# Hybrid attention and convolution block with a routed 32-expert feed-forward

A Trainium2 kernel in raw Bass, and a series of changes to it. Each change is traced through the code, then its result is given.

The kernel normalizes the input, runs attention and gated convolution branches with weights split into a high and a low part, and adds their merged result to the residual. It then routes each token to 4 of 32 experts and handles each expert as a chunk of 64 slots: `gather` collects token rows with a one-hot matmul, `wide` applies the up, gate and down weights, and `scatter` adds the weighted result into PSUM banks 0 to 3. The sync engine streams expert weights through eight `ring` slots, six loads per expert, and experts that overflow their chunk are served by a further loop of `nov` turns. Banks 4 to 7 and regions of `work` are reused from expert to expert. Every hand-over between the engines is a semaphore count that rises through the whole kernel, such as `weights_used`, `xe_ready`, `aT_ready`, `ysb_ready` and `scattered`.

## The inputs

The reference program's inputs, by name, type and shape:

~~~text
x: float32 [1, 256, 1024]
g_mix: float32 [1, 1024]
w_in: float32 [1, 1024, 6656]
b_in: float32 [1, 6656]
sinks: float32 [1, 16]
w_conv: float32 [1, 3, 1024]
w_attn_o: float32 [1, 1024, 1024]
w_conv_o: float32 [1, 1024, 1024]
w_out: float32 [1, 1024, 1024]
g_ffn: float32 [1, 1024]
w_router: float32 [1, 1024, 32]
b_router: float32 [1, 32]
w_gate: float32 [1, 32, 1024, 1024]
b_gate: float32 [1, 32, 1024]
w_up: float32 [1, 32, 1024, 1024]
b_up: float32 [1, 32, 1024]
w_down: float32 [1, 32, 1024, 1024]
b_down: float32 [1, 32, 1024]
g_final: float32 [1024]
~~~

## The kernel

This version passes the check below. Parts that the changes do not touch are left out, as marked.

~~~python
from contextlib import ExitStack
import concourse.bass as bass
import numpy as np
from concourse import mybir
F32 = mybir.dt.float32
F32R = mybir.dt.float32r
BF16 = mybir.dt.bfloat16
I32 = mybir.dt.int32
U32 = mybir.dt.uint32
ALU = mybir.AluOpType
ACT = mybir.ActivationFunctionType
AX = mybir.AxisListType
P = 128
D = 1024
KB = D // P
T = 256
TT = T // P
HD = 64
NQ = D // HD
NKV = NQ // 4
NE = 32
TOPK = 4
EPS = 1e-5
LIMIT, ALPHA = 7.0, 1.702
CW = 64
CAP = 64
NJ = T * TOPK // CAP - 1
NK = T // CAP - 1
NEVER = 999.0
MASKED = -3.0e38
PW = 256
NIN = 6 * NKV + 2
NP1 = NIN + 12
RING1 = 3
RUN = 4
RUNS = KB // RUN
RING = 32 // RUN
AREAS = RUN // 2
PHYS = [2, 3, 4, 5, 1, 0, 6, 7]
EP = 3 * RUNS
UNROLL = 4
# ... lines 42 to 45 left out
C_IOTA = 768
C_COS, C_SIN = 832, 1088
C_COL = 1344
C_UP = 1346
C_SEL = 1410
C_W = 1442
# ... lines 52 to 72 left out
    def __init__(self, eng, sem):
        self.eng, self.sem, self.n, self.base = eng, sem, 0, 0
    def link(self, ins):
        ins.then_inc(self.sem, 1)
        self.n += 1
        self.eng.wait_ge(self.sem, self.base + self.n)
    def begin_loop(self, i, per_turn):
        self.at, self.per_turn, self.before = self.n, per_turn, self.base
        self.base = self.before + i * per_turn
    def end_loop(self, turns):
        assert self.n - self.at == self.per_turn, (self.n - self.at, self.per_turn)
        self.base = self.before
        self.n = self.at + self.per_turn * turns
def hybrid_block(nc, A, out):
    ctx = ExitStack()
    with ctx:
        def sb(name, shape, dt=F32):
            return ctx.enter_context(nc.sbuf_tensor(name, shape, dt))
        def sem(name):
            return ctx.enter_context(nc.semaphore(name))
# ... lines 93 to 114 left out
        G = sb("G", [P, TT, CW], BF16)
# ... lines 116 to 122 left out
        psum = ctx.enter_context(nc.psum_tensor("psum", [P, 8, 512], F32))
        def slot(s):
            return ring[:, s // AREAS, (s % AREAS) * KB * PW:(s % AREAS + 1) * KB * PW]
        def parts(name, at, shape):
            return nc.alloc_sbuf_tensor_at(name, shape, F32R, offset=at)
        def at_slot(s):
            return ring_at + s * KB * PW * 4
        hH, hL = parts("hH", at_slot(3), [P, KB, T]), parts("hL", at_slot(4), [P, KB, T])
        zH, zL = parts("zH", at_slot(5), [P, KB, T]), parts("zL", at_slot(6), [P, KB, T])
        aH, aL = parts("aH", at_slot(7), [P, KB, T]), parts("aL", at_slot(8), [P, KB, T])
        wH, wL = (parts("wH", at_slot(12), [P, 2, 2, KB, P]),
                  parts("wL", at_slot(14), [P, 2, 2, KB, P]))
        mH, mL = parts("mH", mt_at, [P, KB, T]), parts("mL", normed_at, [P, KB, T])
        ga = slot(9).rearrange("p (k t) -> p k t", k=KB)
        gc = slot(10).rearrange("p (k t) -> p k t", k=KB)
        kz = slot(11).rearrange("p (g h t) -> p g h t", g=NKV, h=2)
        h2k = h2b.rearrange("p a t (k i) -> p a (t k) i", k=KB)
        ph1 = nc.alloc_sbuf_tensor_at("ph1", [P, 3072], F32, offset=ph1_at)
        kT = ph1[:, 0:512].rearrange("p (b t) -> p b t", b=2)
        V = ph1[:, 512:1024].rearrange("p (a c) -> p a c", a=TT)
        vcur = ph1[:, 1024:1152].rearrange("p (a c) -> p a c", a=TT)
        q = ph1[:, 1152:1664].rearrange("p (b t) -> p b t", b=2)
        sm = work[:, 0:1536]
        pT = work[:, 1536:3072].rearrange("p (n q) -> p n q", q=P)
        raw = work[:, 3072:3584].rearrange("p (b t) -> p b t", b=2)
        swp = work[:, 3584:4096].rearrange("p (b t) -> p b t", b=2)
        ccs = ph1[:, 1664:2176].rearrange("p (b t) -> p b t", b=2)
        u = work[:, 4096:4096 + 2 * (T + 2)].rearrange("p (b t) -> p b t", b=2)
        ycv = ph1[:, 2176:2688].rearrange("p (b t) -> p b t", b=2)
        xT = work[:, 0:2048].rearrange("p (k t) -> p k t", k=KB)
        squares = [work[:, at:at + PW] for at in (2048, 2304, 3584, 3840, 4096, 4352, 4608, 4864)]
        Gw = work[:, 0:256].rearrange("p (t h c) -> p t h c", t=TT, h=2)
        S = work[:, 256:512]
        xe = work[:, 512:1024].rearrange("p (k c) -> p k c", k=KB)
        gm = work[:, 1024:1536]
        sg = work[:, 1536:2048]
        uc = work[:, 2048:2560]
        act = work[:, 2560:3072]
        act_runs = act.rearrange("p (h i r) -> p h i r", i=P, r=RUN)
        aT = work[:, 3072:3584].rearrange("p (k c) -> p k c", k=KB)
        bdn = normed[0:NE, 0, :]
        bias = work[0:3 * NE, 0:2048].rearrange("p (m n) -> p m n", m=2)
        ysb = work[:, 3584:4096]
        ysq = work[:, 1024:3072].rearrange("p (b n) -> p b n", b=2 * TT)
        onehot = work[:, 4096:4352].rearrange("p (t k e) -> p t k e", t=TT, k=TOPK)
        lg = work[:, 4352:4416].rearrange("p (t e) -> p t e", t=TT)
        top8 = work[:, 4416:4432].rearrange("p (t k) -> p t k", t=TT)
        topf = work[:, 4432:4448].rearrange("p (t k) -> p t k", t=TT)
        topw = work[:, 4448:4456].rearrange("p (t k) -> p t k", t=TT)
        tops = work[:, 4456:4458]
        topi = sb("topi", [P, TT, 8], U32)
        more = work[:, 4608:4608 + NK * NE]
        bv = ph1[:, 2688:2688 + PW]
        wT = sb("wT", [NE, T])
        Gr = work[:, 4712:4840].rearrange("p (t c) -> p t c", t=TT)
        slot_r = work[:, 4840:4904]
        posT = work[0:NE, 4096:4096 + T]
        ovF = work[0:NE, 4360:4360 + NK]
        ovn, ovo = work[0:NE, 4372:4373], work[0:NE, 4373:4374]
        ovE, ovK, ovR = (work[0:NE, 4380 + n * NJ:4380 + (n + 1) * NJ] for n in range(3))
        posO = work[:, 4608:4608 + TT * NJ].rearrange("p (t j) -> p t j", t=TT)
        wgtO = work[:, 4608 + 2 * NJ:4608 + 4 * NJ].rearrange("p (t j) -> p t j", t=TT)
        eid = sb("eid", [1, NJ], I32)
        ident, tri, ones = cst[:, C_ID:C_ID + P], cst[:, C_TRI:C_TRI + P], cst[:, C_ONE:C_ONE + P]
        iota = cst[:, C_IOTA:C_IOTA + CW]
        count_up = cst[:, C_UP:C_UP + CW]
        g1T, bT, wcT, g2T = parT[:, 0:8], parT[:, 8:60], parT[:, 60:84], parT[:, 84:92]
        piece_full = [sem(f"piece_full{s}") for s in range(RING1)]
        slot_full = [sem(f"slot_full{s}") for s in range(RING)]
        weights_used = sem("weights_used")
        x_in, par_in, cst_in, small_in = sem("x_in"), sem("par_in"), sem("cst_in"), sem("small_in")
        picked, pick_ready = sem("picked"), sem("pick_ready")
        bias_in, bias_cut, bias_rest = sem("bias_in"), sem("bias_cut"), sem("bias_rest")
        dve_step, act_step, pool_step = sem("dve_step"), sem("act_step"), sem("pool_step")
        ssq_ready, ms_ready, rstd_ready, normed_ready = (sem("ssq_ready"), sem("ms_ready"), sem("rstd_ready"),
                                                         sem("normed_ready"))
        par_turned, par_ready, x_turned, hT_ready = sem("par_turned"), sem("par_ready"), sem("x_turned"), sem("hT_ready")
        blocks_done = sem("blocks_done")
        wH_ready = sem("wH_ready")
        wL0_ready, wL1_ready = sem("wL0_ready"), sem("wL1_ready")
        hH_ready, zH_ready, zL_ready, aH_ready = sem("hH_ready"), sem("zH_ready"), sem("zL_ready"), sem("aH_ready")
        msum_ready, mH_ready = sem("msum_ready"), sem("mH_ready")
        raw_ready, kz_ready = sem("raw_ready"), sem("kz_ready")
        rotated = sem("rotated")
        bank6_read = sem("bank6_read")
        cc_ready, u_ready, vcur_ready = sem("cc_ready"), sem("u_ready"), sem("vcur_ready")
# ... lines 209 to 219 left out
        nov_ready, wgt_ready, wT_turned, wT_ready = (sem("nov_ready"), sem("wgt_ready"), sem("wT_turned"),
                                                     sem("wT_ready"))
        G_ready, Gw_ready, gathered, xe_ready = sem("G_ready"), sem("Gw_ready"), sem("gathered"), sem("xe_ready")
        gmin_ready, sig_ready, act_ready = sem("gmin_ready"), sem("sig_ready"), sem("act_ready")
        act_turned, aT_ready, S_turned, S_ready, ysb_ready, scattered = (
            sem("act_turned"), sem("aT_ready"), sem("S_turned"), sem("S_ready"), sem("ysb_ready"), sem("scattered"))
        ov_pe, ov_dve = sem("ov_pe"), sem("ov_dve")
        bdn_in = sem("bdn_in")
        gfin_in, x2g_ready, out_done = sem("gfin_in"), sem("x2g_ready"), sem("out_done")
        out_ready = [sem(f"out_ready{t}") for t in range(TT)]
        def pieces(w):
            return w.rearrange("(k p) n -> p k n", p=P)
# ... lines 232 to 234 left out
        KCOL, VCOL = D // PW, D // PW + 1
        first = (D + 512) // PW
        CB, CC, CX, GA, GC = (first + 4 * n for n in range(5))
        body_cols = [0, CC, CX, CB, GA, GC]
        def phys(r):
            return PHYS[r]
        block = ctx.enter_context(nc.Block())
        @block.sync
        def _(sp):
            def load1(s, src):
                sp.dma_start(slot(s).rearrange("p (k n) -> p k n", k=KB), src).then_inc(piece_full[s], 16)
            sp.dma_start(xres[:, :, :], A["x"][0].rearrange("(t p) d -> p t d", p=P)).then_inc(x_in, 16)
            load1(0, w_in[:, :, KCOL * PW:(KCOL + 1) * PW])
            load1(1, w_in[:, :, VCOL * PW:(VCOL + 1) * PW])
            load1(2, w_in[:, :, 0:PW])
            def slot_split(n):
                sp.wait_ge(wL0_ready, n + (1 - RING1))
                sp.wait_ge(wL1_ready, n + (1 - RING1))
            ahead = [(0, 1), (0, 2), (0, 3), (0, 4), (0, 5), (1, 0)]
            with sp.Fori(0, NKV - 1) as i:
                for at, (later, c) in enumerate(ahead):
                    slot_split(i * 6 + (3 + at))
                    load1((3 + at) % RING1, w_in[:, :, bass.ds(i * PW + (body_cols[c] + later) * PW, PW)])
            n = NIN - 5
            tail = [w_in[:, :, (body_cols[c] + NKV - 1) * PW:(body_cols[c] + NKV) * PW] for c in range(1, 6)]
            tail += [w[:, :, i * PW:(i + 1) * PW] for i in range(NKV) for w in (w_co, w_ao)]
            tail += [w_o[:, :, i * PW:(i + 1) * PW] for i in range(NKV)]
            for nth, src in enumerate(tail):
                if nth == 7:
                    sp.wait_ge(o_ready, NKV)
                    for m, name in enumerate(("b_up", "b_gate")):
                        for part in range(3):
                            sp.dma_start(bias[part * NE:(part + 1) * NE, m, :], A[name][0]).then_inc(bias_in, 16)
                slot_split(n)
                load1(n % RING1, src)
                n += 1
            def load_expert(e, c, wait):
                for r in range(EP):
                    s = phys((c * EP + r) % RING)
                    wait(r, s)
                    src = experts[r // RUNS][bass.ds(e, 1), :, r % RUNS, :, :]
                    sp.dma_start(ring[:, s, :], src.rearrange("a p r n -> p (a r n)")).then_inc(slot_full[s], 16)
            def expert_turn(it, first):
                for c in range(UNROLL):
                    def wait(r, s):
                        p = c * EP + r
                        if not (first and p < RING):
                            sp.wait_ge(weights_used, it * (UNROLL * EP) + (p + 1 - RING))
                        else:
                            for area in range(s * AREAS, (s + 1) * AREAS):
                                if area < RING1:
                                    slot_split(max(n for n in range(NP1) if n % RING1 == area) + RING1)
                                elif area < 12:
                                    sp.wait_ge(blocks_done, 2 * (NIN + 2 * NKV))
                                    sp.wait_ge(merged_ready, NKV)
                                else:
                                    sp.wait_ge(blocks_done, 2 * NP1)
                    load_expert(it * UNROLL + c, c, wait)
            expert_turn(0, True)
            with sp.Fori(1, NE // UNROLL) as it:
                expert_turn(it, False)
            sp.wait_ge(nov_ready, 1)
            nov = sp.value_load(novt[0:1, 0:1], min_val=0, max_val=NJ)
            with sp.If(nov > 0):
                sp.wait_ge(ov_dve, 3)
                with sp.Fori(0, nov) as j:
                    sp.wait_ge(ysb_ready, j + NE)
                    e = sp.value_load(eid[0:1, bass.ds(j, 1)], min_val=0, max_val=NE - 1)
                    load_expert(e, 0, lambda r, s: None)
            for t in range(TT):
                sp.wait_ge(out_ready[t], 1)
                sp.dma_start(out[0, t * P:(t + 1) * P, :], normed[:, t, :]).then_inc(out_done, 16)
            sp.wait_ge(out_done, 16 * TT)
        @block.tensor
        def _(pe):
            def bank(b, lo=0, n=512):
                return psum[:, b, lo:lo + n]
            def project_T(b, n, par, src):
                high, low = src
                for m in range(2):
                    pe.wait_ge((wL0_ready, wL1_ready)[m], n + 1)
                    for k in range(KB):
                        for w, x in ((wH, low), (wH, high), (wL, high)):
                            mm = pe.matmul(bank(b, m * T, T), w[:, par, m, k, :], x[:, k, :],
                                           start=(k == 0 and x is low), stop=(k == KB - 1 and w is wL))
                    mm.then_inc(blocks_done, 1)
            def project(b, n, par, src):
                high, low = src
                pe.wait_ge(wL0_ready, n + 1)
                pe.wait_ge(wL1_ready, n + 1)
                for t in range(TT):
                    for k in range(KB):
                        for x, w in ((low, wH), (high, wH), (high, wL)):
                            mm = pe.matmul(bank(b, t * PW, PW).rearrange("p (m n) -> p m n", m=2),
                                           x[:, k, t * P:(t + 1) * P], w[:, par, :, k, :],
                                           start=(k == 0 and x is low), stop=(k == KB - 1 and w is wL))
                mm.then_inc(blocks_done, 2)
            def turn_normed(done):
                for k in range(KB):
                    for t in range(TT):
                        tr = pe.transpose(bank(3 + k // 2, (k % 2) * T + t * P, P), normed[:, t, k * P:(k + 1) * P], ident)
                    if k % 2:
                        tr.then_inc(done, 1)
            pe.wait_ge(cst_in, 16)
            pe.wait_ge(par_in, 64)
            pe.transpose(bank(7, 0, 92), params[:, :], ident[0:92, 0:92]).then_inc(par_turned, 1)
            pe.wait_ge(normed_ready, 2)
            turn_normed(x_turned)
            pe.wait_ge(par_ready, 1)
# ... lines 344 to 387 left out
            for i in range(NKV):
                for src in ((zH, zL), (aH, aL)):
                    if n >= NIN + 3:
                        pe.wait_ge(branch_read, n - NIN - 2)
                    if i == 0 and src[0] is zH:
                        pe.wait_ge(zL_ready, NKV)
                    elif i == 0:
# ... lines 395 to 397 left out
            def turn_x1(i):
                pe.wait_ge(x1_ready, i + 1)
                if i == 3:
                    pe.wait_ge(xT_ready, 1)
                for k in range(2):
                    for t in range(TT):
                        at = i * PW + k * P
                        tr = pe.transpose(bank(3 + i % 3, k * T + t * P, P), xres[:, t, at:at + P], ident)
                tr.then_inc(x1_turned, 1)
            def route(i):
                pe.wait_ge(xT_ready, i + 1)
                for k in range(2 * i, 2 * i + 2):
                    for t in range(TT):
                        mm = pe.matmul(bank(7 - t, 0, NE), xT[:, k, t * P:(t + 1) * P], wr[:, k, :],
                                       start=(k == 0), stop=(k == KB - 1))
                if i == NKV - 1:
                    mm.then_inc(logits_ready, 1)
# ... lines 415 to 434 left out
            def gather(nth):
                pe.wait_ge(G_ready, nth + 1)
                for k in range(KB):
                    for t in range(TT):
                        for part in range(3):
                            mm = pe.matmul(bank(6, k * CW, CW), h2b[:, part, t, k * P:(k + 1) * P], G[:, t, :],
                                           start=(t == 0 and part == 0), stop=(t == TT - 1 and part == 2))
                mm.then_inc(gathered, 1)
            def spread_r(nth, b=7):
                pe.wait_ge(Gr_ready, nth + 1)
                for t in range(TT):
                    mm = pe.matmul(bank(b, 256, CW), ones, Gr[:, t, :], start=(t == 0), stop=(t == TT - 1))
                mm.then_inc(slot_r_done, 1)
            def wide(b, src, c, first_r, uses, bias_of):
                if bias_of is not None:
                    for h in range(2):
                        pe.matmul(psum[64 * h:64 * h + 64, b, :], chosen[:, :], bias3[:, bias_of, h * 512:(h + 1) * 512],
                                  start=True, stop=False, tile_position=(0, 64 * h))
                for r in range(first_r, first_r + RUNS):
                    s = phys((c * EP + r) % RING)
                    pe.wait_ge(slot_full[s], uses(c * EP + r))
                    w = ring[:, s, :].rearrange("p (k n) -> p k n", k=RUN)
                    for k2 in range(RUN):
                        k = RUN * (r % RUNS) + k2
                        for h in range(2):
                            mm = pe.matmul(psum[64 * h:64 * h + 64, b, :], src[:, k, :], w[:, k2, h * 512:(h + 1) * 512],
                                           start=(bias_of is None and k == 0), stop=(k == KB - 1),
                                           tile_position=(0, 64 * h))
                    mm.then_inc(weights_used, 1)
            def scatter(nth, chunk):
                pe.wait_ge(ysb_ready, chunk)
                pe.wait_ge(S_ready, chunk)
                for t in range(TT):
                    for h in range(2):
                        pe.matmul(bank(2 * t + h), S[64 * h:64 * h + 64, t * P:(t + 1) * P],
                                  ysb[64 * h:64 * h + 64, :], start=False, stop=False, skip_group_check=True,
                                  tile_position=(64 * h, 0)).then_inc(scattered, 1)
            def turn_weights(j):
                pe.wait_ge(Gw_ready, j + 1)
                for t in range(TT):
                    tr = pe.transpose(bank(4, t * P, P), Gw[:, t, :, :].rearrange("p h c -> p (h c)"), ident)
                tr.then_inc(S_turned, 1)
            def turn_act(j):
                pe.wait_ge(act_ready, j + 1)
                for b in range(4):
                    tr = pe.transpose(bank(5, b * P, P), act_runs[:, b // RUN, :, b % RUN], ident)
                tr.then_inc(act_turned, 1)
            def spread_down_bias():
                pe.wait_ge(wgt_ready, 1)
                for t in range(TT):
                    tr = pe.transpose(bank(6, t * P, P)[0:NE], wgt[:, t, 0:NE], ident)
                tr.then_inc(wT_turned, 1)
                pe.wait_ge(wT_ready, 1)
                pe.wait_ge(bdn_in, 16)
                pe.wait_ge(x1_ready, NKV)
                for t in range(TT):
                    for h in range(2):
                        pe.matmul(bank(2 * t + h), ident, xres[:, t, h * 512:(h + 1) * 512], start=True, stop=False,
                                  skip_group_check=True)
                        pe.matmul(bank(2 * t + h), wT[:, t * P:(t + 1) * P], bdn[:, h * 512:(h + 1) * 512], start=False,
                                  stop=False, skip_group_check=True).then_inc(scattered, 1)
            def expert(j, c, uses):
                pe.wait_ge(xe_ready, j + 1)
                pe.wait_ge(picked, j + 1)
                if j is not first_expert:
                    pe.wait_ge(S_ready, j)
                wide(4, xe, c, 0, uses, 0)
                if j is first_expert:
                    spread_down_bias()
                else:
                    pe.wait_ge(ysb_ready, j)
                gather(j + 1)
                spread_r(j + 1)
                wide(5, xe, c, RUNS, uses, 1)
                if j is not first_expert:
                    scatter(j, j)
                turn_act(j)
                turn_weights(j)
                pe.wait_ge(aT_ready, j + 1)
                wide(7, aT, c, 2 * RUNS, uses, None)
            pe.wait_ge(low_ready, NKV)
            gather(0)
            pe.wait_ge(bias_rest, 2)
            spread_r(0, 5)
            first_expert = 0
            for c in range(UNROLL):
                expert(c, c, lambda p: 16 * (p // RING + 1))
            first_expert = None
            with pe.Fori(1, NE // UNROLL) as it:
                def uses(p):
                    return it * (16 * UNROLL * EP // RING) + 16 * (p // RING + 1)
                for c in range(UNROLL):
                    expert(it * UNROLL + c, c, uses)
            scatter(NE, NE)
            pe.wait_ge(nov_ready, 1)
            nov = pe.value_load(novt[0:1, 0:1], min_val=0, max_val=NJ)
            with pe.If(nov > 0):
                pe.wait_ge(xe_ready, NE + 1)
                for t in range(TT):
                    pe.transpose(psum[0:NE, 6, t * P:(t + 1) * P], pos[:, t, 0:NE], ident)
                for t in range(TT):
                    mm = pe.matmul(psum[0:NE, 6, 256:257], Mf[:, t, :], cst[:, C_ONE:C_ONE + 1], start=(t == 0),
                                   stop=(t == TT - 1))
                mm.then_inc(ov_pe, 1)
                pe.wait_ge(ov_dve, 1)
                pe.matmul(psum[0:NE, 6, 300:301], tri[0:NE, 0:NE], ovn, start=True, stop=True).then_inc(ov_pe, 1)
                pe.wait_ge(ov_dve, 2)
                pe.matmul(psum[0:1, 6, 320:320 + NJ], cst[0:NE, C_COL:C_COL + 1], ovE, start=True, stop=True)
                for t in range(TT):
                    pe.matmul(bank(6, 352 + t * NJ, NJ), wT[:, t * P:(t + 1) * P], ovE, start=True, stop=True)
                for t in range(TT):
                    pe.matmul(bank(6, 352 + (2 + t) * NJ, NJ), posT[:, t * P:(t + 1) * P], ovE, start=True, stop=False)
                    mm = pe.matmul(bank(6, 352 + (2 + t) * NJ, NJ), ones[0:NE, :], ovK, start=False, stop=True)
                mm.then_inc(ov_pe, 1)
                with pe.Fori(0, nov) as j:
                    def uses(p):
                        return j * 16 + 16 * (NE * EP // RING + 1)
                    gather(j + (NE + 1))
                    spread_r(j + (NE + 1))
                    pe.wait_ge(xe_ready, j + (NE + 2))
                    pe.wait_ge(picked, j + (NE + 1))
                    wide(4, xe, 0, 0, uses, 0)
                    wide(5, xe, 0, RUNS, uses, 1)
                    turn_act(j + NE)
                    turn_weights(j + NE)
                    pe.wait_ge(aT_ready, j + (NE + 1))
                    wide(7, aT, 0, 2 * RUNS, uses, None)
                    scatter(j + (NE + 1), j + (NE + 1))
        @block.scalar
        def _(act_e):
            act_e.dma_start(cst[:, :], A["constants"]).then_inc(cst_in, 16)
            act_e.dma_start(params[0:8, :], A["g_mix"][0].rearrange("(r c) -> r c", c=P)).then_inc(par_in, 16)
            act_e.dma_start(params[8:60, :], A["b_in"][0].rearrange("(r c) -> r c", c=P)).then_inc(par_in, 16)
            act_e.dma_start(params[60:84, :], A["w_conv"][0].rearrange("j (r c) -> (j r) c", c=P)).then_inc(par_in, 16)
            act_e.dma_start(params[84:92, :], A["g_ffn"][0].rearrange("(r c) -> r c", c=P)).then_inc(par_in, 16)
            act_e.dma_start(bv, A["b_in"][0:1, VCOL * PW:(VCOL + 1) * PW].partition_broadcast(P)).then_inc(small_in, 16)
            act_e.dma_start(snk[:, :], A["sinks"][0:1, :].partition_broadcast(P)).then_inc(small_in, 16)
            act_e.dma_start(gbc[:, :], A["g_ffn"][0:1, :].partition_broadcast(P)).then_inc(small_in, 16)
            act_e.dma_start(wr[:, :, :], A["w_router"][0].rearrange("(k p) e -> p k e", p=P)).then_inc(small_in, 16)
            act_e.dma_start(brt[:, :], A["b_router"][0:1, :].partition_broadcast(P)).then_inc(small_in, 16)
            def square_sums(col):
                for t in range(TT):
                    nc.scalar.activation(normed[:, t, :], xres[:, t, :], ACT.Square,
                                         accum_out=small[:, col + t:col + t + 1]).then_inc(ssq_ready, 1)
            def split_high(n, s, uses, par, fresh=False):
                act_e.wait_ge(piece_full[s], uses)
                for m in range(2):
                    if not fresh:
                        act_e.wait_ge(blocks_done, n * 2 + (m - 3))
                    nc.scalar.copy(wH[:, par, m, :, :],
                                   slot(s).rearrange("p (k n) -> p k n", k=KB)[:, :, m * P:(m + 1) * P],
                                   ).then_inc(wH_ready, 1)
            def split_high_in_turn(i, c):
                split_high(i * 6 + (2 + c), (2 + c) % RING1, i * 32 + 16 * ((2 + c) // RING1 + 1), c % 2)
# ... lines 589 to 609 left out
            with act_e.Fori(0, NKV) as i:
# ... lines 611 to 637 left out
                for which, b, col, due in ((ga, 0, GA, 7), (gc, 1, GC, 8)):
# ... lines 639 to 643 left out
                    ins.then_inc(gates_ready, 1)
                    if which is ga:
                        split_high_in_turn(i, 6)
                        act_e.wait_ge(pT_turned, i + 1)
# ... lines 648 to 665 left out
                    act_e.wait_ge(msum_ready, i + 1)
                    nc.scalar.copy(mH[:, 2 * i:2 * i + 2, :], raw).then_inc(mH_ready, 1)
            def cut_high(i):
                act_e.wait_ge(xg_ready, i + 1)
                at = slice(32 * i, 32 * i + 32)
                nc.scalar.copy(h2k[:, 0, :, at], xg[:, i % 2].rearrange("p t k i -> p (t k) i")).then_inc(high_ready, 1)
            def cut_mid(i):
                act_e.wait_ge(rest_ready, i + 1)
                at = slice(32 * i, 32 * i + 32)
                nc.scalar.copy(h2k[:, 1, :, at], xg[:, i % 2].rearrange("p t k i -> p (t k) i")).then_inc(mid_ready, 1)
            def copy_r(nth, b=7):
                act_e.wait_ge(slot_r_done, nth + 1)
                nc.scalar.copy(slot_r, psum[:, b, 256:256 + CW]).then_inc(slot_r_ready, 1)
            for i in range(NKV):
                if i < NKV - 1:
                    n = NIN + 2 * NKV + i
                    split_high(n + 1, (n + 1) % RING1, 16 * ((n + 1) // RING1 + 1), (n + 1) % 2)
                act_e.wait_ge(x1_ready, i + 1)
                for t in range(TT):
                    nc.scalar.activation(squares[TT * i + t], xres[:, t, i * PW:(i + 1) * PW], ACT.Square,
                                         accum_out=small[:, 12 + 4 * t + i:13 + 4 * t + i]).then_inc(ssq_ready, 1)
                cut_high(i)
                if i < NKV - 1:
                    act_e.wait_ge(x1_turned, i + 1)
                    nc.scalar.copy(xT[:, 2 * i:2 * i + 2, :].rearrange("p k t -> p (k t)"),
                                   psum[:, 3 + i % 3, :]).then_inc(xT_ready, 1)
                cut_mid(i)
            act_e.wait_ge(blocks_done, 2 * NP1)
            act_e.dma_start(bdn, A["b_down"][0]).then_inc(bdn_in, 16)
            act_e.dma_start(gbc[:, :], A["g_final"].rearrange("(a d) -> a d", a=1).partition_broadcast(P)).then_inc(gfin_in, 16)
            act_e.wait_ge(shifted_ready, 1)
            nc.scalar.activation(topw, topw, ACT.Exp).then_inc(topexp_ready, 1)
            def take_act(j):
                act_e.wait_ge(act_turned, j + 1)
                nc.scalar.copy(aT.rearrange("p (h b) c -> p b h c", h=2),
                               psum[:, 5, :].rearrange("p (b h c) -> p b h c", b=4, h=2)).then_inc(aT_ready, 1)
            def take_y(used):
                act_e.wait_ge(weights_used, used)
                nc.scalar.copy(ysb, psum[:, 7, :]).then_inc(ysb_ready, 1)
            def squash(j):
                act_e.wait_ge(gmin_ready, j + 1)
                nc.scalar.activation(sg, gm, ACT.Sigmoid, scale=ALPHA).then_inc(sig_ready, 1)
            copy_r(0, 5)
            act_e.wait_ge(wT_turned, 1)
            nc.scalar.copy(wT[:, :], psum[0:NE, 6, 0:256]).then_inc(wT_ready, 1)
            with act_e.Fori(0, NE // UNROLL) as it:
                for c in range(UNROLL):
                    j = it * UNROLL + c
                    copy_r(j + 1)
                    squash(j)
                    take_act(j)
                    take_y(it * (UNROLL * EP) + (c + 1) * EP)
            act_e.wait_ge(ysb_ready, NE)
            act_e.wait_ge(nov_ready, 1)
            nov = act_e.value_load(novt[0:1, 0:1], min_val=0, max_val=NJ)
            with act_e.If(nov > 0):
                with act_e.Fori(0, nov) as j:
                    copy_r(j + (NE + 1))
                    squash(j + NE)
                    take_act(j + NE)
                    take_y(j * EP + (NE + 1) * EP)
            for b in range(2 * TT):
                act_e.wait_ge(scattered, nov * 4 + (4 * NE + b + 1))
                nc.scalar.activation(ysq[:, b, :], psum[:, b, :], ACT.Square, scale=D ** -0.5,
                                     accum_out=small[:, 44 + b:45 + b]).then_inc(ssq_ready, 1)
            act_e.wait_ge(rstd_ready, RSTD0 + 1)
            act_e.wait_ge(x2g_ready, 2)
            nc.scalar.activation(normed[:, 0, :], normed[:, 0, :], ACT.Copy, scale=small[:, 52:53]).then_inc(out_ready[0], 1)
        @block.vector
        def _(dve):
            v = nc.vector
            steps = Steps(dve, dve_step)
            def ms(col):
                v.tensor_scalar(small[:, col + 2:col + 4], small[:, col:col + 2], 1.0 / D, EPS, ALU.mult,
                                ALU.add).then_inc(ms_ready, 1)
            def rotate(dst):
                for quarter in range(4):
                    a, b = 32 * quarter, 32 * (quarter ^ 1)
                    ins = v.tensor_copy(swp[a:a + 32, :, :], raw[b:b + 32, :, :])
                steps.link(ins)
                cos = cst[:, C_COS:C_COS + T].unsqueeze(1).broadcast_to([P, 2, T])
                sin = cst[:, C_SIN:C_SIN + T].unsqueeze(1).broadcast_to([P, 2, T])
                v.tensor_tensor(dst, raw, cos, ALU.mult)
                steps.link(v.tensor_tensor(swp, swp, sin, ALU.mult))
                v.tensor_tensor(dst, dst, swp, ALU.add).then_inc(rotated, 1)
            def split_low(n, par):
                dve.wait_ge(wH_ready, n * 2 + 2)
                s = (n if isinstance(n, int) else par[0]) % RING1
                p2 = n % 2 if isinstance(n, int) else par[1]
                v.tensor_tensor(wL[:, p2, 1, :, :], slot(s).rearrange("p (k n) -> p k n", k=KB)[:, :, P:2 * P],
                                wH[:, p2, 1, :, :].bitcast(F32), ALU.subtract).then_inc(wL1_ready, 1)
            def split_low_in_turn(i, c):
                split_low(i * 6 + (2 + c), (2 + c, c % 2))
            dve.wait_ge(cst_in, 16)
            v.memset(u[:, :, 0:2], 0.0)
# ... lines 761 to 863 left out
            def scale_x1(i):
                if i >= 2:
                    dve.wait_ge(low_ready, i - 1)
                dve.wait_ge(x1_ready, i + 1)
                for t in range(TT):
                    at = slice(i * PW, (i + 1) * PW)
                    ins = v.tensor_tensor(xg[:, i % 2, t].rearrange("p k i -> p i k"),
                                          xres[:, t, at].rearrange("p (i k) -> p i k", k=KB),
                                          gbc[:, at].rearrange("p (i k) -> p i k", k=KB), ALU.mult)
                ins.then_inc(xg_ready, 1)
            def rest_of(i):
                dve.wait_ge(high_ready, i + 1)
                dve.wait_ge(xg_ready, i + 1)
                flat = xg[:, i % 2].rearrange("p t k i -> p (t k) i")
                v.tensor_tensor(flat, flat, h2k[:, 0, :, 32 * i:32 * i + 32], ALU.subtract).then_inc(rest_ready, 1)
# ... lines 879 to 921 left out
            def one_hot(nth, table, at):
                if not isinstance(nth, int):
                    dve.wait_ge(gathered, nth)
                for t in range(TT):
                    ins = v.tensor_scalar(G[:, t, :], iota, table[:, t, at], None, ALU.is_equal)
                ins.then_inc(G_ready, 1)
                if not isinstance(nth, int):
                    dve.wait_ge(slot_r_done, nth)
                for t in range(TT):
                    ins = v.tensor_scalar(Gr[:, t, :], iota, table[:, t, at], small[:, 10 + t:11 + t], ALU.is_equal, ALU.mult)
                ins.then_inc(Gr_ready, 1)
# ... lines 933 to 944 left out
            def one_hot_weights(j, table, weights, at):
                for t in range(TT):
                    ins = v.tensor_scalar(Gw[:, t, :, :], iota.unsqueeze(1).broadcast_to([P, 2, CW]), table[:, t, at],
                                          weights[:, t, at], ALU.is_equal, ALU.mult)
                ins.then_inc(Gw_ready, 1)
            def swiglu(j, used):
                dve.wait_ge(weights_used, used + RUNS)
                v.tensor_scalar(uc, psum[:, 4, :], LIMIT, -LIMIT, ALU.min, ALU.max)
                dve.wait_ge(weights_used, used + 2 * RUNS)
                v.tensor_scalar(gm, psum[:, 5, :], LIMIT, None, ALU.min).then_inc(gmin_ready, 1)
                dve.wait_ge(gmin_ready, j + 1)
                v.scalar_tensor_tensor(uc, uc, 1.0, gm, ALU.add, ALU.mult)
                dve.wait_ge(sig_ready, j + 1)
                steps.link(v.tensor_copy(small[:, 60:61], small[:, 0:1]))
                v.tensor_tensor(act, uc, sg, ALU.mult).then_inc(act_ready, 1)
            def take_weights(j):
                dve.wait_ge(S_turned, j + 1)
                v.tensor_copy(S, psum[:, 4, 0:256]).then_inc(S_ready, 1)
            def take_xe(nth, used=None):
                dve.wait_ge(slot_r_ready, nth + 1)
                if used is not None:
                    dve.wait_ge(weights_used, used)
                v.tensor_tensor(xe, psum[:, 6, :].rearrange("p (k c) -> p k c", k=KB),
                                slot_r.unsqueeze(1).broadcast_to([P, KB, CW]), ALU.mult).then_inc(xe_ready, 1)
            take_xe(0)
            steps.link(v.tensor_copy(cnt[:, :], psum[:, 7, 128:128 + NE]))
# ... lines 971 to 1018 left out
            def times_gain(b):
                dve.wait_ge(ssq_ready, SSQ0 + b + 1)
                t, at = b // 2, slice((b % 2) * 512, (b % 2 + 1) * 512)
                v.tensor_tensor(normed[:, t, at], psum[:, b, :], gbc[:, at], ALU.mult).then_inc(x2g_ready, 1)
            def mean_square(t):
                dve.wait_ge(ssq_ready, SSQ0 + 2 * t + 2)
                v.tensor_scalar(small[:, 48 + t:49 + t], small[:, 44 + 2 * t:45 + 2 * t], small[:, 45 + 2 * t:46 + 2 * t], EPS,
                                ALU.add, ALU.add).then_inc(ms_ready, 1)
# ... lines 1027 to 1036 left out
        def _(pool):
            g = nc.gpsimd
            def rstd(nth, col):
                pool.wait_ge(ms_ready, nth)
                g.tensor_tensor(small[:, col + 4:col + 6], small[:, col + 2:col + 4],
                                cst[:, C_COL + 1:C_COL + 2].broadcast_to([P, 2]), ALU.pow).then_inc(rstd_ready, 1)
# ... lines 1043 to 1045 left out
            def split_low(n, s, par):
                pool.wait_ge(wH_ready, n * 2 + 1)
                g.tensor_tensor(wL[:, par, 0, :, :], slot(s).rearrange("p (k n) -> p k n", k=KB)[:, :, 0:P],
                                wH[:, par, 0, :, :].bitcast(F32), ALU.subtract).then_inc(wL0_ready, 1)
# ... lines 1050 to 1061 left out
            def low_of(i):
                pool.wait_ge(mid_ready, i + 1)
                at = slice(32 * i, 32 * i + 32)
                g.tensor_tensor(h2k[:, 2, :, at], xg[:, i % 2].rearrange("p t k i -> p (t k) i"), h2k[:, 1, :, at],
                                ALU.subtract).then_inc(low_ready, 1)
# ... lines 1067 to 1080 left out
            def choose(e, nth):
                if nth is not None:
                    pool.wait_ge(act_turned, nth)
                g.tensor_copy(chosen[:, :], pick[:, bass.ds(e, 1)].broadcast_to([3 * NE, CW])).then_inc(picked, 1)
# ... lines 1085 to 1099 left out
_INS = ["x", "g_mix", "w_in", "b_in", "sinks", "w_conv", "w_attn_o", "w_conv_o", "w_out", "g_ffn", "w_router", "b_router",
        "w_gate", "b_gate", "w_up", "b_up", "w_down", "b_down", "g_final"]
def kernel(**inputs):
# ... lines 1103 to 1108 left out
    for name, a in given.items():
        arrays[f"in_{name}"] = a
        args[name] = nc.dram_tensor(f"in_{name}", a.shape, mybir.dt.from_np(a.dtype), kind="ExternalInput").ap()
    out = nc.dram_tensor("out_0", (1, T, D), F32, kind="ExternalOutput").ap()
# ... lines 1113 to 1116 left out
~~~

## The check

Each version is built for the chip and then run in the instruction-level simulator with its race detector on. The run must end, and the outputs must be finite and agree with the reference within bounds. A version can fail by a data race (a PSUM bank conflict among them), a semaphore race, a deadlock, NaN or inf, wrong values, a read of memory that it has not written, or a refusal by the build. The simulator fills memory that was never written with NaN and refuses most reads of bytes that still belong to an earlier tile.

## Change 1, to the kernel above

~~~diff
--- before.py
+++ after.py
@@ -499,15 +499,13 @@
                 if j is not first_expert:
                     pe.wait_ge(S_ready, j)
                 wide(4, xe, c, 0, uses, 0)
+                wide(5, xe, c, RUNS, uses, 1)
                 if j is first_expert:
                     spread_down_bias()
                 else:
-                    pe.wait_ge(ysb_ready, j)
+                    scatter(j, j)
                 gather(j + 1)
                 spread_r(j + 1)
-                wide(5, xe, c, RUNS, uses, 1)
-                if j is not first_expert:
-                    scatter(j, j)
                 turn_act(j)
                 turn_weights(j)
                 pe.wait_ge(aT_ready, j + 1)
~~~

The change issues `wide(5, ...)` directly after `wide(4, ...)` and moves `scatter(j, j)` ahead of `gather(j + 1)` and `spread_r(j + 1)`, dropping the separate `ysb_ready` wait. Two things are to be checked: whether `copy_r`, `squash` and `swiglu` can all advance with `spread_r(j + 1)` behind `wide(5, ...)`, and whether the `ysb_ready` wait inside `scatter` keeps `spread_r` off bank 7 until `take_y` has read it.

Up to `spread_r(j + 1)` the tensor engine waits for `xe_ready` and `picked` at j + 1, `S_ready` and `ysb_ready` at j, `G_ready` and `Gr_ready` at j + 2, and `slot_full`; expert 0 adds the waits of `spread_down_bias`. The kernel above meets these same counts, apart from the `slot_full` of the runs of `wide(5, ...)`, before its `wide(5, ...)`, so none of them needs `gmin_ready`, `sig_ready` or `act_ready` of expert j. The loads for `wide(5, ...)` wait for runs eight earlier, and those of expert 0 for counts of the earlier phases. So `spread_r(j + 1)` issues, `copy_r(j + 1)` completes, `squash(j)` finds `gmin_ready`, and `swiglu` raises `act_ready` for `turn_act(j)`.

Bank 7 holds the result of the preceding `wide(7, ...)` until `take_y` has read it and raised `ysb_ready` to j. `scatter(j, j)` opens with that wait and stands ahead of `spread_r` on the same queue. `copy_r(j + 1)` reads bank 7 before `take_act(j)` raises the `aT_ready` that releases the next `wide(7, ...)`.

Bank 5 is free for the earlier `wide(5, ...)`, since the previous `aT_ready` followed `take_act`. `S` and `ysb` are rewritten only after `turn_weights(j)` and `wide(7, ...)`, both behind `scatter`.

Verdict: it passes the check.

Result: the version passed the check.

## Change 2, to the kernel above

This one passes the check and is taken as given; some later changes start from it.

~~~diff
--- before.py
+++ after.py
@@ -529,7 +529,6 @@
             pe.wait_ge(nov_ready, 1)
             nov = pe.value_load(novt[0:1, 0:1], min_val=0, max_val=NJ)
             with pe.If(nov > 0):
-                pe.wait_ge(xe_ready, NE + 1)
                 for t in range(TT):
                     pe.transpose(psum[0:NE, 6, t * P:(t + 1) * P], pos[:, t, 0:NE], ident)
                 for t in range(TT):
@@ -711,11 +710,10 @@
             with act_e.Fori(0, NE // UNROLL) as it:
                 for c in range(UNROLL):
                     j = it * UNROLL + c
+                    squash(j)
                     copy_r(j + 1)
-                    squash(j)
                     take_act(j)
                     take_y(it * (UNROLL * EP) + (c + 1) * EP)
-            act_e.wait_ge(ysb_ready, NE)
             act_e.wait_ge(nov_ready, 1)
             nov = act_e.value_load(novt[0:1, 0:1], min_val=0, max_val=NJ)
             with act_e.If(nov > 0):
~~~

## Change 3, to the kernel above

~~~diff
--- before.py
+++ after.py
@@ -298,7 +298,7 @@
             with sp.If(nov > 0):
                 sp.wait_ge(ov_dve, 3)
                 with sp.Fori(0, nov) as j:
-                    sp.wait_ge(ysb_ready, j + NE)
+                    sp.wait_ge(scattered, j * 4 + 4 * (NE + 1))
                     e = sp.value_load(eid[0:1, bass.ds(j, 1)], min_val=0, max_val=NE - 1)
                     load_expert(e, 0, lambda r, s: None)
             for t in range(TT):
~~~

The change makes the sync engine's overflow loop wait on `scattered` instead of `ysb_ready` before it loads an expert's weights. Two things are to be checked: whether `scattered` at `j * 4 + 4 * (NE + 1)` implies that every earlier `wide` has finished reading the `ring` slots, and whether the tensor engine reaches that count without first needing `slot_full` from the load that waits for it.

`spread_down_bias` raises `scattered` by 4, experts 1 to 31 by 124 and `scatter(NE, NE)` by 4, which makes 132, or `4 * (NE + 1)`. Each overflow turn ends with a `scatter` that adds 4. Turn j of the sync loop therefore waits for the last matmul of the `scatter` after the `wide(7, ...)` of expert 31, or after that of overflow turn j - 1. The slots in `ring` are read as the moving operand of matmuls in `wide`, and the Trainium skill's page "TensorE: Matmul & The Clock Gate" states that matmuls start and complete in program order. All earlier reads of the six slots have ended when the count arrives.

For j = 0 the count 132 comes from `scatter(NE, NE)`, which stands before `pe.If` and waits only for `ysb_ready` and `S_ready` at NE. For j = 1 the count 136 needs tensor turn 0, whose `slot_full` value of 400 (16 times 25) comes from the loads of sync turn 0, already issued. In general the wait of turn j needs loads of turns up to j - 1 and never its own, so no circle closes.

Verdict: it passes the check.

Result: the version passed the check.

## Change 4, on top of change 2

~~~diff
--- before.py
+++ after.py
@@ -515,7 +515,7 @@
             pe.wait_ge(low_ready, NKV)
             gather(0)
             pe.wait_ge(bias_rest, 2)
-            spread_r(0, 5)
+            spread_r(0)
             first_expert = 0
             for c in range(UNROLL):
                 expert(c, c, lambda p: 16 * (p // RING + 1))
@@ -710,10 +710,11 @@
             with act_e.Fori(0, NE // UNROLL) as it:
                 for c in range(UNROLL):
                     j = it * UNROLL + c
+                    copy_r(j + 1)
                     squash(j)
-                    copy_r(j + 1)
                     take_act(j)
                     take_y(it * (UNROLL * EP) + (c + 1) * EP)
+            act_e.wait_ge(ysb_ready, NE)
             act_e.wait_ge(nov_ready, 1)
             nov = act_e.value_load(novt[0:1, 0:1], min_val=0, max_val=NJ)
             with act_e.If(nov > 0):
~~~

The change restores the scalar engine's `copy_r`, `squash` order and its `ysb_ready` wait, and lets `spread_r(0)` use its default bank 7. Two things are to be checked: whether columns 256:320 of the bank that `copy_r(0, 5)` reads hold the result of `spread_r(0)`, and whether the write to bank 7 is kept apart from the read of `psum[:, 7, 128:128 + NE]` into `cnt`.

`spread_r(nth, b=7)` writes `bank(b, 256, CW)`, so `spread_r(0)` puts its sums into columns 256:320 of bank 7. The reader is still `copy_r(0, 5)`, which takes `psum[:, 5, 256:320]`. The two share only `slot_r_done`, and a count of 1 carries no bank number. Columns 256:384 of bank 5 are ones that `turn_x1(2)` filled with transposed `xres`; the factors summed from `Gr` are not there.

`slot_r` therefore lacks the per-slot factor `small[:, 10 + t]`. `take_xe(0)` multiplies the gathered rows by it, so `xe` for expert 0 is wrongly scaled, and `wide` and `scatter` carry the error into the tokens of that chunk. Later calls use bank 7 on both sides.

The copy into `cnt` reads columns 128:160 of bank 7, apart from 256:320. It stands behind `take_xe(0)`, which waits for `slot_r_ready` at 1, and `copy_r(0, 5)` raises that only after `slot_r_done` has reached 1. The write has ended before this read, so the order holds there, and what comes out is wrong numbers for expert 0's tokens.

Verdict: it gives wrong values.

Result: the version gave wrong values.

~~~text
output 0 (1, 256, 1024): relative error 1.043e-01 (under 2e-2 is asked for); farthest at (0, 82, 354): 1.6049003601074219 for -3.5517072677612305
~~~

## Change 5, on top of change 2

~~~diff
--- before.py
+++ after.py
@@ -529,6 +529,7 @@
             pe.wait_ge(nov_ready, 1)
             nov = pe.value_load(novt[0:1, 0:1], min_val=0, max_val=NJ)
             with pe.If(nov > 0):
+                pe.wait_ge(xe_ready, NE + 1)
                 for t in range(TT):
                     pe.transpose(psum[0:NE, 6, t * P:(t + 1) * P], pos[:, t, 0:NE], ident)
                 for t in range(TT):
@@ -704,15 +705,15 @@
             def squash(j):
                 act_e.wait_ge(gmin_ready, j + 1)
                 nc.scalar.activation(sg, gm, ACT.Sigmoid, scale=ALPHA).then_inc(sig_ready, 1)
-            copy_r(0, 5)
+            copy_r(0)
             act_e.wait_ge(wT_turned, 1)
             nc.scalar.copy(wT[:, :], psum[0:NE, 6, 0:256]).then_inc(wT_ready, 1)
             with act_e.Fori(0, NE // UNROLL) as it:
                 for c in range(UNROLL):
                     j = it * UNROLL + c
                     squash(j)
+                    take_act(j)
                     copy_r(j + 1)
-                    take_act(j)
                     take_y(it * (UNROLL * EP) + (c + 1) * EP)
             act_e.wait_ge(nov_ready, 1)
             nov = act_e.value_load(novt[0:1, 0:1], min_val=0, max_val=NJ)
~~~

The change restores the tensor engine's `xe_ready` wait, lets `copy_r(0)` use its default bank 7, and moves `take_act(j)` ahead of `copy_r(j + 1)`. Two things are to be checked: whether `copy_r(0)` reads the bank that `spread_r(0, 5)` writes, and whether `copy_r(j + 1)` has read bank 7 before `wide(7, ...)`, released by `aT_ready`, writes it.

`spread_r(0, 5)` writes columns 256:320 of bank 5, and `copy_r(0)` now reads those columns of bank 7. `slot_r` for the first chunk then does not hold the factors summed from `Gr`. This is a fault of values, which the comparison of outputs sees after the run has ended; the next one is met inside expert 0.

In the loop the scalar engine now issues `squash(0)`, `take_act(0)`, `copy_r(1)`. `take_act(0)` raises `aT_ready` to 1, the count on which the tensor engine holds `wide(7, aT, ...)`. Its first matmul writes `psum[0:64, 7, :]`, all 512 columns, and its other wait is `slot_full`, raised by loads. `copy_r(1)` reads `psum[:, 7, 256:320]` after `take_act(0)`, so `aT_ready` says nothing of it.

The read does reach the tensor engine through `slot_r_ready` at 2, `take_xe(1)` and `xe_ready` at 2, but `expert` waits for that count only at the start of expert 1, behind this `wide(7, ...)`. The restored `xe_ready` wait stands in the overflow branch, later still. Read and write of bank 7 can meet in the same quadrants.

Verdict: it fails with a data race.

Result: the version failed with a data race.

~~~text
PsumBankConflict: PSUM bank conflict (core 0): PE WRITE(psum) and the earlier Activation READ(psum) both use PSUM bank 7, partitions 0-31, and nothing orders them: the earlier instruction is Activation instruction #223 and engine PE is only synchronized with Activation instructions through #222. Two engines may not access one 2048-byte PSUM bank within the same 32-partition quadrant at the same time, reads included and whether or not their bytes overlap (here partitions 0-127 on Activation and 0-63 on PE): the bank is one single-ported RAM per partition and the hardware does not arbitrate. On trn2 the NEFF runs to completion and NRT reports TRAINIUM_NC_ERROR_TYPE_PSUM_COLLISION (NRT_EXEC_COMPLETED_WITH_ERR, code 1004), a colliding read can return corrupted data and a colliding Activation or DVE write is mostly dropped; measured for every pairing of a PE write, an Activation read or write and a DVE read or write in one block, clean across quadrants and across banks. Order the two with a semaphore wait, or put them on different banks. (neuron-cc's scheduler fences such pairs, in a pass concourse does not run; Tile serializes the accesses to each PSUM bank.)
[cut]
~~~
